# A change to a kernel

A Trainium2 kernel in raw Bass. Each change is traced through the code before it is run; then its result is given, and at the end why.

## The inputs

From the reference program:

~~~python
D_MODEL = 2048
BATCH = 1
SEQ = 256
DEPTH = 2
N_MIXERS = 2
N_HEADS = 16
HEAD_DIM = D_MODEL // N_HEADS
DSA_KV_HEADS = 4
DSA_GROUP = N_HEADS // DSA_KV_HEADS
IDX_HEADS = 16
IDX_DIM = 128
TOPK_MAX = 256
Q_BLOCK = 128
D_FF = 5632
CONV_WIDTH = 3
ROPE_THETA = 10000.0
NORM_EPS = 1e-6
N_A_LAYERS = (DEPTH + 1) // 2
N_B_LAYERS = DEPTH // 2
DSA_Q_COLS = N_HEADS * HEAD_DIM
DSA_KV_COLS = DSA_KV_HEADS * HEAD_DIM
DSA_QI_COLS = IDX_HEADS * IDX_DIM
DSA_KI_COLS = IDX_DIM
DSA_WI_COLS = IDX_HEADS
DSA_IN_COLS = DSA_Q_COLS + 2 * DSA_KV_COLS + DSA_QI_COLS + DSA_KI_COLS + DSA_WI_COLS
kernel_name = "hybrid_stickbreaking_dsa_convffn"
_drawn_inputs = setup_inputs
def setup_inputs(seed: int = 0) -> dict:
    key = jax.random.key(seed)
    ks = jax.random.split(key, 16)
    f32 = jnp.float32
    def nrm(k, shape, fan_in):
        return jax.random.normal(k, shape, f32) * (fan_in ** -0.5)
    def gain(k, shape):
        return 1.0 + 0.02 * jax.random.normal(k, shape, f32)
    return {
        "x": jax.random.normal(ks[0], (BATCH, SEQ, D_MODEL), f32),
        "attn_norm_g": gain(ks[1], (DEPTH, D_MODEL)),
        "ffn_norm_g": gain(ks[2], (DEPTH, D_MODEL)),
        "sb_w_qkv": nrm(ks[3], (N_A_LAYERS, D_MODEL, 3 * N_HEADS * HEAD_DIM), D_MODEL),
        "sb_w_o": nrm(ks[4], (N_A_LAYERS, N_HEADS * HEAD_DIM, D_MODEL), N_HEADS * HEAD_DIM),
        "dsa_w_in": nrm(ks[5], (N_B_LAYERS, D_MODEL, DSA_IN_COLS), D_MODEL),
        "dsa_q_norm_g": gain(ks[6], (N_B_LAYERS, HEAD_DIM)),
        "dsa_k_norm_g": gain(ks[7], (N_B_LAYERS, HEAD_DIM)),
        "dsa_ik_norm_g": gain(ks[8], (N_B_LAYERS, IDX_DIM)),
        "dsa_w_o": nrm(ks[9], (N_B_LAYERS, N_HEADS * HEAD_DIM, D_MODEL), N_HEADS * HEAD_DIM),
        "ffn_w_up": nrm(ks[10], (DEPTH, D_MODEL, 2 * D_FF), D_MODEL),
        "ffn_conv_w": nrm(ks[11], (DEPTH, CONV_WIDTH, 2 * D_FF), CONV_WIDTH),
        "ffn_conv_b": 0.01 * jax.random.normal(ks[12], (DEPTH, 2 * D_FF), f32),
        "ffn_w_down": nrm(ks[13], (DEPTH, D_FF, D_MODEL), D_FF),
    }
def setup_inputs(seed=0):
    import zlib
    import numpy as np
    out = dict(_drawn_inputs(seed))
    spreads = {}
    factors = {'dsa_q_norm_g': 8.0, 'dsa_k_norm_g': 8.0, 'dsa_ik_norm_g': 3.512, 'ffn_conv_b': 3.808}
    for name, (base, spread) in spreads.items():
        noise = np.random.default_rng([zlib.crc32(name.encode()), seed]).standard_normal(out[name].shape)
        drawn = base * np.exp(spread * noise) if base else spread * noise
        out[name] = __import__('jax').numpy.asarray(drawn.astype(out[name].dtype))
    for name, factor in factors.items():
        out[name] = (out[name] * factor).astype(out[name].dtype)
    return out
~~~

## The kernel

This version passes the check below. Parts that the changes do not touch are left out, as marked.

~~~python
from contextlib import ExitStack
import numpy as np
import concourse.bass as bass
from concourse import mybir
F32 = mybir.dt.float32
F32R = mybir.dt.float32r
ALU = mybir.AluOpType
ACT = mybir.ActivationFunctionType
AX = mybir.AxisListType
P = 128
D = 2048
T = 256
KT = D // P
# ... lines 14 to 21 left out
EPS = 1e-6
# ... lines 23 to 28 left out
WO = 4 * 8
# ... lines 30 to 39 left out
BASE_WO = (QKV0, L1_Q + 4 * PAIRS)
NPIECES = BASE_WO[1] + WO + UP + DN
GROUPS = 4 + 2 * UPG + 4
V_GAIN = 0
V_CONV = 4 * KT
V_DSA = V_CONV + 2 * UPG * 32
# ... lines 46 to 51 stand in the diff
            return to.enter_context(nc.sbuf_tensor(name, shape, dt))
        def sem(name):
            return ctx.enter_context(nc.semaphore(name))
        psum = ctx.enter_context(nc.psum_tensor("psum", [P, 8, 512], F32))
# ... lines 56 to 58 left out
        xres = sb("xres", [P, KT, T])
        xg = sb("xg", [P, KT, 2 * T], F32R)
        vecs = sb("vecs", [P, NV + 1])
        avg_d = sb("avg_d", [P, P])
        rs = sb("rs", [P, T + 2])
        part = sb("part", [P, 4, T])
        upad = sb("upad", [P, 4, T + 2])
        conv = sb("conv", [P, 4, T])
        gates = sb("gates", [P, 4, T])
# ... lines 68 to 71 left out
        cst = sb("cst", [P, NC], F32, att_ctx)
        idr = sb("idr", [P, P], F32R, att_ctx)
        with ExitStack() as l0:
            sbm_r = sb("sbm_r", [P, P], F32R, l0)
            rsq = sb("rsq", [P, T], F32, l0)
            tq = sb("tq", [P, 2, T], F32, l0)
            tk = sb("tk", [P, 2, T], F32, l0)
            q0 = sb("q0", [P, 2, T], F32, l0)
            k0 = sb("k0", [P, 2, T], F32, l0)
# ... lines 81 to 93 stand in the diff
        k_all = sb("k_all", [P, KVH, T], F32, l1)
        ki = sb("ki", [P, T], F32, l1)
        tu = sb("tu", [P, 2, T], F32, l1)
# ... lines 97 to 119 left out
        wi_s = sb("wi_s", [P, 2, NH], F32, l1)
        rcs = sb("rcs", [P, 2], F32, l1)
        raw_full = [sem(f"raw_full{s}") for s in range(RING)]
# ... lines 123 to 131 stand in the diff
        ub_copied, up_scaled, tap0, tap1, tap2 = sem("ub_copied"), sem("up_scaled"), sem("tap0"), sem("tap1"), sem("tap2")
        silu_ready, gated, h_hi, h_ready = sem("silu_ready"), sem("gated"), sem("h_hi"), sem("h_ready")
        up_sum = sem("up_sum")
        qb_copied, kb_copied, q_sum, k_sum = sem("qb_copied"), sem("kb_copied"), sem("q_sum"), sem("k_sum")
        q_scaled, k_scaled, q_hi, k_hi = sem("q_scaled"), sem("k_scaled"), sem("q_hi"), sem("k_hi")
        q_ready, k_ready, v_hi, v_ready = sem("q_ready"), sem("k_ready"), sem("v_hi"), sem("v_ready")
        sp_sum, sp_hi, aw_exp, aw_hi = sem("sp_sum"), sem("sp_hi"), sem("aw_exp"), sem("aw_hi")
        z_ready, az_ready, e_ready, l_ready, sp_ready = (sem(n) for n in ("z_ready", "az_ready", "e_ready", "l_ready", "sp_ready"))
        la_ready, a_ready, o_ready = sem("la_ready"), sem("a_ready"), sem("o_ready")
        att_hi, att_ready = sem("att_hi"), sem("att_ready")
        v1_ready, vcur_ready = sem("v1_ready"), sem("vcur_ready")
        tables_ready = sem("tables_ready")
        wi_copied, wi_sum, wi_turned, rcs_s, wis_ready = (sem(n) for n in ("wi_copied", "wi_sum", "wi_turned", "rcs_s", "wis_ready"))
        rb_copied, rb_sum, rb_u, rb_sq = sem("rb_copied"), sem("rb_sum"), sem("rb_u"), sem("rb_sq")
        ms_ready, ln_ready, rsn_ready = sem("ms_ready"), sem("ln_ready"), sem("rsn_ready")
        terms, roped, qr_ready = sem("terms"), sem("roped"), sem("qr_ready")
        lg_ready, rl_ready, sc_half, sc_ready = sem("lg_ready"), sem("rl_ready"), sem("sc_half"), sem("sc_ready")
        topk_s, early_zero = sem("topk_step"), sem("early_zero")
        s_ready, mx_ready, nm_ready, p_ready, rc_ready, pn_ready = (sem(n) for n in ("s_ready", "mx_ready", "nm_ready", "p_ready", "rc_ready", "pn_ready"))
        tr_ready, pt_ready, av_ready = sem("tr_ready"), sem("pt_ready"), sem("av_ready")
        wg = w_all.rearrange("n p k -> p n k")
        tri, neg_one = cst[:, C_TRI:C_TRI + P], cst[:, C_ONE:C_ONE + P]
# ... lines 154 to 161 stand in the diff
            return vecs[:, bass.ds(V_GAIN + m * KT + tile, 1)]
        def times(i, n):
            return 0 if i is None else i * n
        block = ctx.enter_context(nc.Block())
        @block.sync
# ... lines 167 to 172 stand in the diff
                    sp_q.wait_ge(lo_ready, i * RING + s + 1)
                    sp_q.dma_start(raw[:, s, :], wg[:, bass.ds(i * RING + RING + s, 1), :]).then_inc(raw_full[s], 16)
# ... lines 175 to 187 stand in the diff
                if c >= NPIECES:
                    return
                act.wait_ge(raw_full[c % RING], times(i, 16 * per // RING) + 16 * (c // RING + 1))
                if c >= RING or i is not None:
# ... lines 192 to 211 stand in the diff
                    act.wait_ge(x_ready, group)
                act.copy(part[:, :, :], psum[:, bank0:bank0 + 4, T:2 * T]).then_inc(b_copied, 1)
            def out_groups(base, per, m, e0=0, tail=None, head=None):
                for g in range(4):
                    for e in range(e0 if g == 0 else 0, per):
                        if head and g == 0:
                            head(e)
                        split(base + g * per + e + RING)
                        if tail and g == 0:
# ... lines 221 to 235 stand in the diff
                    act.wait_ge(gains_in, 16)
                norm(0, g)
            def l0_ab(j):
# ... lines 239 to 249 stand in the diff
            def l0_pair(j, i, per, first):
                for e in range(12):
                    split((0 if i is not None else 12 * j) + e + RING, i, per)
# ... lines 253 to 259 stand in the diff
                        l0_out(j - 1)
                    if e == 3:
                        act.wait_ge(piece_used, n0 + 4)
                        if not first:
                            act.wait_ge(q_ready, j)
                        act.copy(tq[:, :, :], psum[:, 0:2, T:2 * T]).then_inc(qb_copied, 1)
                    if e == 7:
                        act.wait_ge(piece_used, n0 + 8)
# ... lines 268 to 274 stand in the diff
                                act.wait_ge(z_ready, j)
                            act.copy(dst[:, :, 0, :], src[:, :, :]).then_inc(done, 1)
                    if e == 9:
# ... lines 278 to 293 stand in the diff
                        act.wait_ge(rs_ready, 1)
# ... lines 295 to 305 stand in the diff
            def l0_tail(e):
                if e == 1:
                    l0_ab(PAIRS - 1)
# ... lines 309 to 311 left out
            def conv_scalars(layer, i, val, k, j):
                return vecs[:, bass.ds(V_CONV + layer * UPG * 32 + times(i, 32) + val * 16 + k * 4 + j, 1)]
            def up_slot(layer, i, e, base):
                val = int(e >= 15)
                u = 2 * UPG * layer + 2 * i + val
                f = UPG * layer + i
                if e in (7, 15):
                    act.wait_ge(piece_used, base + 16 * i + e + 1)
                    act.copy(part[:, :, :], psum[:, 4 * val:4 * val + 4, T:2 * T]).then_inc(ub_copied, 1)
                if e in (8, 16):
                    act.wait_ge(up_scaled, u + 1)
                    for k in range(4):
                        last = act.activation(conv[:, k, :], upad[:, k, 0:T], ACT.Identity,
                                              scale=conv_scalars(layer, i, val, k, 0), bias=conv_scalars(layer, i, val, k, 3))
                    last.then_inc(tap0, 1)
                if e == 10:
                    act.wait_ge(tap2, u + 1)
                    act.activation(gates[:, :, :], conv[:, :, :], ACT.Silu).then_inc(silu_ready, 1)
                if e == 19:
                    act.wait_ge(gated, f + 1)
                    act.copy(hid[:, bass.ds(4 * i, 4), 0:T], gates[:, :, :]).then_inc(h_hi, 1)
            def mlp_layer(layer):
                base = BASE_WO[layer] + WO
                m = 1 + 2 * layer
                for e in range(7):
                    split(base + e + RING)
                    if e == 0:
                        norm(m, 3)
# ... lines 340 to 347 stand in the diff
                        up_slot(layer, i, e, base)
                out_groups(base + UP, FT // 2, 2 + 2 * layer, 7)
            mlp_layer(0)
            act.dma_start(cst[:, :], consts_in[:, 0:NC]).then_inc(cst_in, 16)
            def evac_index(B, bank0, last_piece):
                act.wait_ge(piece_used, last_piece + 1)
# ... lines 354 to 356 left out
                act.copy(tu[:, :, TI:T], psum[:, bank0:bank0 + 2, n:2 * n]).then_inc(rb_copied, 1)
            def evac(B, bank0, nh, last_piece, nb):
                act.wait_ge(piece_used, last_piece + 1)
                act.wait_ge(qr_ready, B)
                act.copy(tu[:, 0:nh, :], psum[:, bank0:bank0 + nh, T:2 * T]).then_inc(rb_copied, 1)
                if nb is not None:
                    act.wait_ge(rb_u, nb + 1)
                    act.activation(usq[:, 0:nh, :], tu[:, 0:nh, :], ACT.Square).then_inc(rb_sq, 1)
            def norm_scale(nh, nb):
                act.wait_ge(ms_ready, nb + 1)
                act.activation(rsn[:, 0:nh, :], psum[:, 5, 0:nh * T].rearrange("p (h t) -> p h t", h=nh), ACT.Ln, bias=eps_ap).then_inc(ln_ready, 1)
                act.wait_ge(ln_ready, nb + 1)
                act.activation(rsn[:, 0:nh, :], rsn[:, 0:nh, :], ACT.Exp, scale=-0.5).then_inc(rsn_ready, 1)
# ... lines 370 to 381 left out
            def prt_copy(t):
                act.wait_ge(tr_ready, t + 1)
                act.copy(prt[:, :, :], psum[:, 6:8, 0:384]).then_inc(pt_ready, 1)
            def out_hi(t):
                act.wait_ge(av_ready, t + 1)
                act.copy(att[:, bass.ds(2 * t, 2), 0:T], psum[:, 4, :].rearrange("p (h t) -> p h t", h=2)).then_inc(att_hi, 1)
            def set_v(g):
                act.copy(v_cur[:, :, :], v_all[:, :, bass.ds(g * P, P)]).then_inc(vcur_ready, 1)
            for e in range(4):
                split(L1_QI0 + e + RING)
                if e == 0:
                    norm(2, 3)
                    act.wait_ge(cst_in, 32)
                    act.copy(idr[:, :], ident).then_inc(id_ready, 1)
# ... lines 396 to 403 left out
            act.wait_ge(piece_used, L1_KI + 4)
            act.copy(wi_t[:, :], psum[:, 3, T:2 * T]).then_inc(wi_copied, 1)
# ... lines 406 to 433 left out
            act.wait_ge(piece_used, L1_V + 8)
# ... lines 435 to 463 left out
        def _(dve):
            def split(c, i=None, per=0):
                if c >= NPIECES:
# ... lines 467 to 472 stand in the diff
                    split(g)
                for k in range(4):
# ... lines 475 to 486 stand in the diff
                dve.wait_ge(acc_free, GROUPS * (o // 8) + (4 + 2 * UPG) * (o // 4 % 2) + g + 1)
                dve.tensor_tensor(xres[:, 4 * g:4 * g + 4, :], xres[:, 4 * g:4 * g + 4, :], part[:, :, :], ALU.add).then_inc(x_ready, 1)
            def out_groups(base, per, m, e0=0, tail=None, head=None):
                for g in range(4):
                    for e in range(e0 if g == 0 else 0, per):
                        if head and g == 0:
                            head(e)
                        split(base + g * per + e + RING)
                        if tail and g == 0:
# ... lines 496 to 502 stand in the diff
            def l0_out(j):
                dve.wait_ge(att_hi, j + 1)
                dst = att[:, bass.ds(2 * j, 2), :]
                dve.tensor_tensor(dst[:, :, T:2 * T], psum[:, 7, :].rearrange("p (h t) -> p h t", h=2), f32(dst[:, :, 0:T]),
# ... lines 507 to 520 stand in the diff
                        dve.wait_ge(rsq_ready, 1)
                    if e == 1 and not first:
                        l0_aw_lo(j - 1)
                    if e == 3 and not first:
                        l0_out(j - 1)
                    for at_e, b_done, tmp, summed, scale, dst, done, bank in (
                            (3, qb_copied, tq, q_sum, rsq[:, :], q0, q_scaled, 0), (7, kb_copied, tk, k_sum, rs[:, 0:T], k0, k_scaled, 2)):
# ... lines 528 to 546 stand in the diff
                                                            in1=f32(v_hl[:, st, 0, :]), op0=ALU.mult, op1=ALU.subtract)
                        last.then_inc(v_ready, 1)
            l0_pair(0, None, 0, True)
# ... lines 550 to 557 left out
            def conv_scalars(layer, i, val, k, j):
                return vecs[:, bass.ds(V_CONV + layer * UPG * 32 + times(i, 32) + val * 16 + k * 4 + j, 1)]
            def up_slot(layer, i, e):
                val = int(e >= 15)
                u = 2 * UPG * layer + 2 * i + val
                f = UPG * layer + i
                if e in (7, 15):
                    dve.wait_ge(ub_copied, u + 1)
                    dve.tensor_tensor(part[:, :, :], psum[:, 4 * val:4 * val + 4, 0:T], part[:, :, :], ALU.add).then_inc(acc_free, 1)
                    dve.wait_ge(acc_free, GROUPS * layer + 4 + 2 * i + val + 1)
                    dve.tensor_tensor(upad[:, :, 2:T + 2], part[:, :, :], over_heads(rs[:, 0:T], 4), ALU.mult).then_inc(up_scaled, 1)
                if e in (9, 17):
                    dve.wait_ge(tap0, u + 1)
                    for j, done in ((1, tap1), (2, tap2)):
# ... lines 572 to 574 left out
                        last.then_inc(done, 1)
                        dve.wait_ge(done, u + 1)
                if e == 18:
                    dve.wait_ge(silu_ready, f + 1)
                    dve.tensor_tensor(gates[:, :, :], gates[:, :, :], conv[:, :, :], ALU.mult).then_inc(gated, 1)
                if e == 20:
                    dve.wait_ge(h_hi, f + 1)
                    dst = hid[:, bass.ds(4 * i, 4), :]
                    dve.tensor_tensor(dst[:, :, T:2 * T], gates[:, :, :], f32(dst[:, :, 0:T]), ALU.subtract).then_inc(h_ready, 1)
            def mlp_layer(layer):
                base = BASE_WO[layer] + WO
                m = 1 + 2 * layer
                if layer == 0:
                    dve.wait_ge(pads_zero, 1)
                    dve.wait_ge(vecs_in_s, 16)
                for e in range(7):
# ... lines 591 to 593 left out
                    if e == 4:
                        recip(m)
                        dve.wait_ge(rs_ready, m + 1)
# ... lines 597 to 602 left out
            def evac_index(B, bank0):
                n = T - TI
                dve.wait_ge(rb_copied, B + 1)
                dve.tensor_tensor(tu[:, :, TI:T], psum[:, bank0:bank0 + 2, 0:n], tu[:, :, TI:T], ALU.add).then_inc(rb_sum, 1)
# ... lines 607 to 639 left out
            def rope_prev(B, kind, nb=None, parts=(0, 1)):
                if kind == "ki":
                    rope(B, 1, nb, rope_c[:, 2, :], rope_s[:, 2, :], ki[:, :].unsqueeze(1))
                elif kind == "qi":
                    first = isinstance(B, int) and B == 0
# ... lines 645 to 705 left out
            def out_lo(t):
                dve.wait_ge(att_hi, PAIRS + t + 1)
                dst = att[:, bass.ds(2 * t, 2), :]
# ... lines 709 to 745 left out
            dve.tensor_tensor(wi_t[:, :], psum[:, 3, 0:T], wi_t[:, :], ALU.add).then_inc(wi_sum, 1)
# ... lines 747 to 799 left out
            def l1_tail(e):
                if e in (0, 1):
                    rope_prev(18, "q", 10, (e,))
                if e == 2:
                    out_lo(6)
                if e == 5:
# ... lines 806 to 825 stand in the diff
                n = T - TI
                for ct in range(2):
                    out2 = psum[:, bank0 + ct, 0:2 * n].rearrange("p (a t) -> p a t", a=2)
                    for kk in range(4):
                        w = slice(kk * 256 + ct * P, kk * 256 + (ct + 1) * P)
                        both = xg[:, k0_ + kk, :].rearrange("p (a t) -> p a t", a=2)[:, :, TI:T]
                        mm(out2, w_hi[:, s, w], both, first and kk == 0)
                        last = mm(psum[:, bank0 + ct, 0:n], w_lo[:, s, w], xg[:, k0_ + kk, TI:T])
                last.then_inc(piece_used, 1)
            def proj_tokens(c, i, per, places, kts, k0_, cols, first):
                pe.wait_ge(lo_ready, times(i, per) + c + 1)
                s = c % RING
                for kk in range(kts):
                    w = slice(kk * cols, (kk + 1) * cols)
                    for th in range(2):
                        k = k0_ + kk
                        new = first and kk == 0 and places[th][1]
                        x_hi, x_lo = xg[:, k, th * P:(th + 1) * P], xg[:, k, T + th * P:T + (th + 1) * P]
                        mm(places[th][0], x_hi, w_hi[:, s, w], new)
                        mm(places[th][0], x_hi, w_lo[:, s, w])
# ... lines 846 to 859 stand in the diff
                    n = GROUPS * layer + n0 + g
                    if g >= 2 or n0:
                        pe.wait_ge(acc_free, n - 1)
# ... lines 863 to 869 stand in the diff
                pe.wait_ge(q_ready, j + 1)
                pe.wait_ge(k_ready, j + 1)
# ... lines 872 to 892 stand in the diff
                pe.wait_ge(v_ready, j + 1)
                if not (isinstance(j, int) and j == 0):
# ... lines 895 to 918 stand in the diff
                    if e == 9:
# ... lines 920 to 925 stand in the diff
            def l0_tail(e):
                if e == 1:
                    l0_tri(PAIRS - 1)
                if e == 3:
                    l0_av(PAIRS - 1)
            def wo0_ready(e):
                if e == 0:
                    pe.wait_ge(k_ready, PAIRS)
                pe.wait_ge(att_ready, e + 1)
            out_groups(BASE_WO[0], 0, 8, att, 0, wo0_ready, l0_tail)
            def up_body(layer, i, fi, base, m):
                for e in range(16):
# ... lines 938 to 944 stand in the diff
                    if m is not None and e == 4:
                        pe.wait_ge(acc_free, GROUPS * layer + 4)
                        stat(m, 4)
            def mlp_layer(layer):
                base = BASE_WO[layer] + WO
                up_body(layer, 0, None, base, 1 + 2 * layer)
                with pe.Fori(1, UPG) as i:
                    up_body(layer, i, i, base, None)
                out_groups(base + UP, layer, FT // 2, hid, 4 + 2 * UPG,
                           lambda e: pe.wait_ge(h_ready, UPG * layer + e // 2 + 1))
            mlp_layer(0)
            def mean_squares(nh, nb):
# ... lines 957 to 959 left out
                mm(psum[:, 5, 0:nh * T], avg_h, usq[:, 0:nh, :], True).then_inc(ms_ready, 1)
# ... lines 961 to 994 left out
            def values(t, n_v):
# ... lines 996 to 1000 left out
                mm(o[:, :, P:T], v_cur[:, 1, :], prt[:, :, T:384]).then_inc(av_ready, 1)
            def block1(B, i, per, par, prev_nh, prev_nb, t_log, t_score, g_score, t_tr, n_v, base):
# ... lines 1003 to 1010 left out
                for e in range(4):
                    if index:
                        proj_index(base + e, i, per, 2 * par, 4 * e, e == 0)
                    else:
                        proj(base + e, i, per, 2 * par, xg, 4, 4 * e, 256, e == 0)
# ... lines 1016 to 1021 left out
                    if e == 3:
                        if t_log is not None:
                            logits(t_log)
                        if t_tr is not None:
                            values(t_tr, n_v)
                        if t_score is not None:
# ... lines 1028 to 1034 stand in the diff
                if e == 0:
                    pe.wait_ge(acc_free, GROUPS)
                    stat(2, 4)
# ... lines 1038 to 1091 left out
def kernel(x, attn_norm_g, ffn_norm_g, sb_w_qkv, sb_w_o, dsa_w_in, dsa_q_norm_g, dsa_k_norm_g, dsa_ik_norm_g, dsa_w_o,
# ... lines 1093 to 1102 left out
    q, k, v, qi, kk, wi = np.split(win, np.cumsum([D, kv, kv, D, P]), axis=1)
# ... lines 1104 to 1118 left out
    vecs = np.concatenate(gains + [taps, np.stack(dsa, axis=1), np.full((P, 1), EPS, np.float32)], axis=1)
# ... lines 1120 to 1133 left out
~~~

## The check

Each version is built for the chip and then run in the instruction-level simulator with its race detector on. The run must end, and the outputs must be finite and agree with the reference within bounds. A version can fail by a data race, a semaphore race, a deadlock, NaN or inf, wrong values, a read of memory that it has not written, or a refusal by the build. The simulator fills memory that was never written with NaN and refuses most reads of bytes that still belong to an earlier tile.

## Change 1, to the kernel above

~~~diff
--- before.py
+++ after.py
@@ -46,6 +46,8 @@
 NV = V_DSA + 3
 C_TRI, C_ONE, C_AVG, C_ID, C_SBM, C_CM, C_COS, C_SIN = 0, 128, 256, 384, 512, 640, 1024, 1280
 NC = 1536
+ZN = 2 * (T + P)
+Z1 = 2 * T
 def build(nc, x_in, w_all, vecs_in, consts_in, out):
     with ExitStack() as ctx:
         def sb(name, shape, dt=F32, to=ctx):
@@ -81,13 +83,13 @@
             q_hl = sb("q_hl", [P, 2, 2, T], F32R, l0)
             k_hl = sb("k_hl", [P, 2, 2, T], F32R, l0)
             v_hl = sb("v_hl", [P, 2, 2, T], F32R, l0)
-            sp_hl = sb("sp_hl", [P, 2, 2, 384], F32R, l0)
-            aw_hl = sb("aw_hl", [P, 2, 2, 384], F32R, l0)
+            sp_hl = sb("sp_hl", [P, 2, ZN], F32R, l0)
+            aw_hl = sb("aw_hl", [P, 2, ZN], F32R, l0)
             tri_r = sb("tri_r", [P, P], F32R, l0)
             neg_r = sb("neg_r", [P, P], F32R, l0)
-            az = sb("az", [P, 2, 384], F32, l0)
-            sp = sb("sp", [P, 2, 384], F32, l0)
-            aw = sb("aw", [P, 2, 384], F32, l0)
+            az = sb("az", [P, ZN], F32, l0)
+            sp = sb("sp", [P, ZN], F32, l0)
+            aw = sb("aw", [P, ZN], F32, l0)
         l1 = att_ctx
         v_all = sb("v_all", [P, 2, 512], F32, l1)
         v_cur = sb("v_cur", [P, 2, P], F32, l1)
@@ -123,9 +125,10 @@
         hi_ready, lo_ready, piece_used = sem("hi_ready"), sem("lo_ready"), sem("piece_used")
         gains_in, vecs_in_s, avg_in, cst_in = sem("gains_loaded"), sem("vecs_loaded"), sem("avg_loaded"), sem("cst_loaded")
         x_loaded = [sem(f"x_loaded{g}") for g in range(4)]
-        stored, pads_zero, ones_set = sem("stored"), sem("pads_zero"), sem("ones_set")
+        stored, pads_zero, ones_set, warm_set = sem("stored"), sem("pads_zero"), sem("ones_set"), sem("warm_set")
+        xg_tile, col_done, tail_sum, tail_ready, tail_stored = sem("xg_tile"), sem("col_done"), sem("tail_sum"), sem("tail_ready"), sem("tail_stored")
         acc_free, b_copied = sem("acc_free"), sem("b_copied")
-        x_ready, sq_ready, sqsum_ready = sem("x_ready"), sem("sq_ready"), sem("sqsum_ready")
+        x_ready, sq_ready, sqsum_ready, fold_ready = sem("x_ready"), sem("sq_ready"), sem("sqsum_ready"), sem("fold_ready")
         xhi_ready, xg_ready = sem("xhi_ready"), sem("xg_ready")
         stat_ready, root_ready, rs_ready = sem("stat_ready"), sem("root_ready"), sem("rs_ready")
         rsq_ready, id_ready = sem("rsq_ready"), sem("id_ready")
@@ -154,8 +157,10 @@
         avg_h, ident = cst[:, C_AVG:C_AVG + P], cst[:, C_ID:C_ID + P]
         cmask = cst[:, C_CM:C_CM + 384]
         cos_t, sin_t = cst[:, C_COS:C_COS + T], cst[:, C_SIN:C_SIN + T]
+        z_all = psum[:, 5:7, :].rearrange("p b c -> p (b c)")[:, 0:ZN]
         THREE = ((0, 0), (0, 1), (1, 0))
         at, width = (0, 128), (128, 256)
+        early_sq = gates[:, :, :], conv[:, :, :], part[:, :, :], upad[:, :, 2:T + 2]
         def f32(ap):
             return ap.bitcast(F32)
         def gain(m, tile):
@@ -167,6 +172,8 @@
         def _(sp_q):
             for n in range(RING):
                 sp_q.dma_start(raw[:, n, :], wg[:, n, :]).then_inc(raw_full[n], 16)
+                sp_q.dma_start(xres[:, 4 * n:4 * n + 4, :], x_in[:, 4 * n:4 * n + 4, :]).then_inc(x_loaded[n], 16)
+            sp_q.dma_start(avg_d[:, :], consts_in[:, NC:NC + P]).then_inc(avg_in, 16)
             loops = (NPIECES - RING) // RING
             with sp_q.Fori(0, loops) as i:
                 for s in range(RING):
@@ -175,13 +182,18 @@
             for n in range(RING * (loops + 1), NPIECES):
                 sp_q.wait_ge(lo_ready, n - RING + 1)
                 sp_q.dma_start(raw[:, n % RING, :], wg[:, n, :]).then_inc(raw_full[n % RING], 16)
+            for ct in range(4):
+                sp_q.wait_ge(tail_ready, ct + 1)
+                sp_q.dma_start(out[:, 12 + ct, :], xres[:, 12 + ct, :]).then_inc(tail_stored, 16)
+            sp_q.wait_ge(tail_stored, 64)
         @block.gpsimd
         def _(pool):
+            pool.memset(part[:, 0:2, :], 0.0).then_inc(warm_set, 1)
             pool.memset(upad[:, :, 0:2], 0.0).then_inc(pads_zero, 1)
-            for g in range(4):
+            for g in range(3):
                 pool.wait_ge(x_ready, 12 + g + 1)
                 pool.dma_start(out[:, 4 * g:4 * g + 4, :], xres[:, 4 * g:4 * g + 4, :]).then_inc(stored, 16)
-            pool.wait_ge(stored, 64)
+            pool.wait_ge(stored, 48)
         @block.scalar
         def _(act):
             def split(c, i=None, per=0):
@@ -192,20 +204,21 @@
                     act.wait_ge(piece_used, times(i, per) + c - RING + 1)
                 act.copy(w_hi[:, c % RING, :], raw[:, c % RING, :]).then_inc(hi_ready, 1)
             def norm(m, g):
-                n = 4 * m + g
                 if m == 0:
                     split(g)
                     act.wait_ge(x_loaded[g], 16)
                 else:
-                    act.wait_ge(x_ready, n - 4 + 1)
+                    act.wait_ge(x_ready, 4 * (m - 1) + g + 1)
                 for k in range(4):
                     act.activation(xg[:, 4 * g + k, 0:T], xres[:, 4 * g + k, :], ACT.Copy, scale=gain(m, 4 * g + k)).then_inc(xhi_ready, 1)
-                if not (m == 0 and g == 0):
-                    act.wait_ge(sqsum_ready, n)
-                act.activation(conv[:, :, :], xres[:, 4 * g:4 * g + 4, :], ACT.Square).then_inc(sq_ready, 1)
+                if m:
+                    if g > 1:
+                        act.wait_ge(sqsum_ready, 3 * m + g - 1)
+                    act.activation(conv[:, :, :] if g else gates[:, :, :], xres[:, 4 * g:4 * g + 4, :], ACT.Square).then_inc(sq_ready, 1)
             def root(m, bank):
                 act.wait_ge(stat_ready, m + 1)
-                act.activation(rs[:, :], psum[:, bank, 0:T + 2], ACT.Sqrt, bias=eps_ap).then_inc(root_ready, 1)
+                n = T + 2 if m % 2 == 0 else T
+                act.activation(rs[:, 0:n], psum[:, bank, 0:n], ACT.Sqrt, bias=eps_ap).then_inc(root_ready, 1)
             def copy_b(group, bank0, last_piece):
                 act.wait_ge(piece_used, last_piece + 1)
                 if group:
@@ -221,15 +234,10 @@
                             tail(e)
                         if g and e == 0 and m < 4:
                             norm(m, g - 1)
-                    copy_b(4 * (m - 1) + g, 4 * (g % 2), base + g * per + per - 1)
+                    if m < 4 or g < 3:
+                        copy_b(4 * (m - 1) + g, 4 * (g % 2), base + g * per + per - 1)
             eps_ap = vecs[:, NV:NV + 1]
             act.dma_start(vecs[:, 0:V_CONV], vecs_in[:, 0:V_CONV]).then_inc(gains_in, 16)
-            act.dma_start(xres[:, 0:4, :], x_in[:, 0:4, :]).then_inc(x_loaded[0], 16)
-            for g in range(1, 4):
-                act.dma_start(xres[:, 4 * g:4 * g + 4, :], x_in[:, 4 * g:4 * g + 4, :]).then_inc(x_loaded[g], 16)
-            act.dma_start(avg_d[:, :], consts_in[:, NC:NC + P]).then_inc(avg_in, 16)
-            act.dma_start(vecs[:, V_CONV:], vecs_in[:, V_CONV:]).then_inc(vecs_in_s, 16)
-            act.dma_start(cst[:, :], consts_in[:, 0:NC]).then_inc(cst_in, 16)
             act.preload_act_table_set("natural_log_exp_and_others")
             for g in range(4):
                 if g == 0:
@@ -239,11 +247,11 @@
                 act.wait_ge(la_ready, j + 1)
                 if not isinstance(j, int) or j > 0:
                     act.wait_ge(a_ready, j)
-                act.activation(aw[:, :, :], psum[:, 5:7, 0:384], ACT.Exp).then_inc(aw_exp, 1)
+                act.activation(aw[:, :], z_all, ACT.Exp).then_inc(aw_exp, 1)
                 act.wait_ge(aw_exp, j + 1)
                 if not isinstance(j, int) or j > 0:
                     act.wait_ge(o_ready, j)
-                act.copy(aw_hl[:, :, 0, :], aw[:, :, :]).then_inc(aw_hi, 1)
+                act.copy(aw_hl[:, 0, :], aw[:, :]).then_inc(aw_hi, 1)
             def l0_out(j):
                 act.wait_ge(o_ready, j + 1)
                 act.copy(att[:, bass.ds(2 * j, 2), 0:T], psum[:, 7, :].rearrange("p (h t) -> p h t", h=2)).then_inc(att_hi, 1)
@@ -253,7 +261,20 @@
                     n0 = 12 * j
                     if e == 1 and not first:
                         l0_ab(j - 1)
-                    if e == 2 and first:
+                    if e == 0 and first:
+                        act.dma_start(cst[:, :], consts_in[:, 0:NC]).then_inc(cst_in, 16)
+                        act.dma_start(vecs[:, V_CONV:], vecs_in[:, V_CONV:]).then_inc(vecs_in_s, 16)
+                    if e < 2 and first:
+                        for g in (2 * e, 2 * e + 1):
+                            act.activation(early_sq[g], xres[:, 4 * g:4 * g + 4, :], ACT.Square).then_inc(sq_ready, 1)
+                    if e == 4 and first:
+                        act.wait_ge(cst_in, 16)
+                        act.copy(idr[:, :], ident)
+                        act.copy(tri_r[:, :], tri)
+                        act.copy(neg_r[:, :], neg_one)
+                        act.copy(sbm_r[:, :], cst[:, C_SBM:C_SBM + P]).then_inc(id_ready, 1)
+                    if e == 6 and first:
+                        act.wait_ge(vecs_in_s, 16)
                         root(0, 7)
                         act.preload_act_table_set("natural_log_exp_and_others")
                     if e == 3 and not first:
@@ -268,7 +289,7 @@
                         if not first:
                             act.wait_ge(k_ready, j)
                         act.copy(tk[:, :, :], psum[:, 2:4, T:2 * T]).then_inc(kb_copied, 1)
-                    for at_e, scaled, src, dst, done in ((4, q_scaled, q0, q_hl, q_hi), (8, k_scaled, k0, k_hl, k_hi)):
+                    for at_e, scaled, src, dst, done in ((7 if first else 4, q_scaled, q0, q_hl, q_hi), (8, k_scaled, k0, k_hl, k_hi)):
                         if e == at_e:
                             act.wait_ge(scaled, j + 1)
                             if not first:
@@ -278,16 +299,16 @@
                         act.wait_ge(z_ready, j + 1)
                         if not first:
                             act.wait_ge(sp_sum, j)
-                        act.activation(az[:, :, :], psum[:, 5:7, 0:384], ACT.Abs).then_inc(az_ready, 1)
+                        act.activation(az[:, :], z_all, ACT.Abs).then_inc(az_ready, 1)
                         act.wait_ge(az_ready, j + 1)
-                        act.activation(az[:, :, :], az[:, :, :], ACT.Exp, scale=-1.0).then_inc(e_ready, 1)
+                        act.activation(az[:, :], az[:, :], ACT.Exp, scale=-1.0).then_inc(e_ready, 1)
                         act.wait_ge(e_ready, j + 1)
-                        act.activation(az[:, :, :], az[:, :, :], ACT.Ln, bias=1.0).then_inc(l_ready, 1)
+                        act.activation(az[:, :], az[:, :], ACT.Ln, bias=1.0).then_inc(l_ready, 1)
                     if e == 11:
                         act.wait_ge(sp_sum, j + 1)
                         if not first:
                             act.wait_ge(la_ready, j)
-                        act.copy(sp_hl[:, :, 0, :], sp[:, :, :]).then_inc(sp_hi, 1)
+                        act.copy(sp_hl[:, 0, :], sp[:, :]).then_inc(sp_hi, 1)
                         act.wait_ge(piece_used, n0 + 12)
                         if not first:
                             act.wait_ge(o_ready, j)
@@ -295,11 +316,6 @@
                         for st in range(2):
                             last = act.activation(v_hl[:, st, 0, :], psum[:, 4, st * T:(st + 1) * T], ACT.Copy, scale=rs[:, T + st:T + st + 1])
                         last.then_inc(v_hi, 1)
-            act.wait_ge(cst_in, 16)
-            act.copy(idr[:, :], ident)
-            act.copy(tri_r[:, :], tri)
-            act.copy(neg_r[:, :], neg_one)
-            act.copy(sbm_r[:, :], cst[:, C_SBM:C_SBM + P]).then_inc(id_ready, 1)
             l0_pair(0, None, 0, True)
             with act.Fori(1, PAIRS) as i:
                 l0_pair(i, i, 12, False)
@@ -340,8 +356,6 @@
                     if e == 4:
                         root(m, 4)
                         act.preload_act_table_set("silu_and_others")
-                if layer == 0:
-                    act.wait_ge(vecs_in_s, 16)
                 with act.Fori(0, UPG) as i:
                     for e in range(7, 23):
                         split(base + e + RING, i, 16)
@@ -467,6 +481,11 @@
                     return
                 dve.wait_ge(hi_ready, times(i, per) + c + 1)
                 dve.tensor_tensor(w_lo[:, c % RING, :], raw[:, c % RING, :], f32(w_hi[:, c % RING, :]), ALU.subtract).then_inc(lo_ready, 1)
+            def fold(m):
+                dve.wait_ge(sqsum_ready, 3 * m + 3)
+                dve.tensor_tensor(gates[:, 0:2, :], gates[:, 0:2, :], gates[:, 2:4, :], ALU.add).then_inc(fold_ready, 1)
+                dve.wait_ge(fold_ready, 2 * m + 1)
+                dve.tensor_tensor(gates[:, 0, :], gates[:, 0, :], gates[:, 1, :], ALU.add).then_inc(fold_ready, 1)
             def norm(m, g):
                 n = 4 * m + g
                 if m == 0:
@@ -475,12 +494,26 @@
                     dve.wait_ge(xhi_ready, 4 * n + k + 1)
                     last = dve.scalar_tensor_tensor(out=xg[:, 4 * g + k, T:2 * T], in0=xres[:, 4 * g + k, :], scalar=gain(m, 4 * g + k),
                                                     in1=f32(xg[:, 4 * g + k, 0:T]), op0=ALU.mult, op1=ALU.subtract)
-                last.then_inc(xg_ready, 1)
-                dve.wait_ge(sq_ready, n + 1)
-                dve.tensor_reduce(gates[:, g, :], conv[:, :, :].rearrange("p k t -> p t k"), AX.X, ALU.add).then_inc(sqsum_ready, 1)
+                    if n == 0:
+                        last.then_inc(xg_tile, 1)
+                if n:
+                    last.then_inc(xg_ready, 1)
+                if m and g:
+                    dve.wait_ge(sq_ready, n + 1)
+                    if g > 1:
+                        dve.wait_ge(sqsum_ready, 3 * m + g - 1)
+                    dve.tensor_tensor(gates[:, :, :], gates[:, :, :], conv[:, :, :], ALU.add).then_inc(sqsum_ready, 1)
+                if m and g == 3:
+                    fold(m)
+            def early_sums(g):
+                dve.wait_ge(sq_ready, g + 1)
+                if g > 1:
+                    dve.wait_ge(sqsum_ready, g - 1)
+                dve.tensor_tensor(gates[:, :, :], gates[:, :, :], early_sq[g], ALU.add).then_inc(sqsum_ready, 1)
             def recip(m):
+                n = T + 2 if m % 2 == 0 else T
                 dve.wait_ge(root_ready, m + 1)
-                dve.reciprocal(rs[:, :], rs[:, :]).then_inc(rs_ready, 1)
+                dve.reciprocal(rs[:, 0:n], rs[:, 0:n]).then_inc(rs_ready, 1)
             def add_group(o, g, bank0):
                 dve.wait_ge(b_copied, o + 1)
                 dve.tensor_tensor(part[:, :, :], psum[:, bank0:bank0 + 4, 0:T], part[:, :, :], ALU.add).then_inc(acc_free, 1)
@@ -496,7 +529,14 @@
                             tail(e)
                         if g and e == 1 and m < 4:
                             norm(m, g - 1)
-                    add_group(4 * (m - 1) + g, g, 4 * (g % 2))
+                    if m < 4 or g < 3:
+                        add_group(4 * (m - 1) + g, g, 4 * (g % 2))
+            def add_last():
+                for ct in range(4):
+                    dve.wait_ge(col_done, ct + 1)
+                    dve.tensor_tensor(part[:, ct, :], psum[:, 4 + ct, 0:T], xres[:, 12 + ct, :], ALU.add).then_inc(tail_sum, 1)
+                    dve.wait_ge(tail_sum, ct + 1)
+                    dve.tensor_tensor(xres[:, 12 + ct, :], psum[:, 4 + ct, T:2 * T], part[:, ct, :], ALU.add).then_inc(tail_ready, 1)
             dve.wait_ge(gains_in, 16)
             for g in range(4):
                 norm(0, g)
@@ -507,14 +547,19 @@
                                   ALU.subtract).then_inc(att_ready, 1)
             def l0_aw_lo(j):
                 dve.wait_ge(aw_hi, j + 1)
-                dve.tensor_tensor(aw_hl[:, :, 1, :], aw[:, :, :], f32(aw_hl[:, :, 0, :]), ALU.subtract).then_inc(a_ready, 1)
+                dve.tensor_tensor(aw_hl[:, 1, :], aw[:, :], f32(aw_hl[:, 0, :]), ALU.subtract).then_inc(a_ready, 1)
             def over_heads(ap, n=2):
                 return ap.unsqueeze(1).to_broadcast([P, n, T])
             def l0_pair(j, i, per, first):
                 n0 = None if i is not None else 12 * j
                 for e in range(12):
                     split((0 if i is not None else 12 * j) + e + RING, i, per)
-                    if e == 2 and first:
+                    if e in (1, 2) and first:
+                        early_sums(e)
+                    if e == 3 and first:
+                        early_sums(3)
+                        fold(0)
+                    if e == 6 and first:
                         recip(0)
                         dve.wait_ge(rs_ready, 1)
                         dve.tensor_scalar(rsq[:, :], rs[:, 0:T], ATT_SCALE, None, ALU.mult).then_inc(rsq_ready, 1)
@@ -528,19 +573,20 @@
                         if e == at_e:
                             dve.wait_ge(b_done, j + 1)
                             dve.tensor_tensor(tmp[:, :, :], psum[:, bank:bank + 2, 0:T], tmp[:, :, :], ALU.add).then_inc(summed, 1)
+                        if e == (6 if first and at_e == 3 else at_e):
                             dve.wait_ge(summed, j + 1)
                             dve.tensor_tensor(dst[:, :, :], tmp[:, :, :], over_heads(scale), ALU.mult).then_inc(done, 1)
-                    for at_e, hi, src, dst, done in ((5, q_hi, q0, q_hl, q_ready), (8, k_hi, k0, k_hl, k_ready)):
+                    for at_e, hi, src, dst, done in ((7 if first else 5, q_hi, q0, q_hl, q_ready), (8, k_hi, k0, k_hl, k_ready)):
                         if e == at_e:
                             dve.wait_ge(hi, j + 1)
                             dve.tensor_tensor(dst[:, :, 1, :], src[:, :, :], f32(dst[:, :, 0, :]), ALU.subtract).then_inc(done, 1)
                     if e == 10:
                         dve.wait_ge(l_ready, j + 1)
-                        dve.scalar_tensor_tensor(out=sp[:, :, :], in0=psum[:, 5:7, 0:384], scalar=0.0, in1=az[:, :, :],
+                        dve.scalar_tensor_tensor(out=sp[:, :], in0=z_all, scalar=0.0, in1=az[:, :],
                                                  op0=ALU.max, op1=ALU.add).then_inc(sp_sum, 1)
                     if e == 11:
                         dve.wait_ge(sp_hi, j + 1)
-                        dve.tensor_tensor(sp_hl[:, :, 1, :], sp[:, :, :], f32(sp_hl[:, :, 0, :]), ALU.subtract).then_inc(sp_ready, 1)
+                        dve.tensor_tensor(sp_hl[:, 1, :], sp[:, :], f32(sp_hl[:, 0, :]), ALU.subtract).then_inc(sp_ready, 1)
                         dve.wait_ge(v_hi, j + 1)
                         for st in range(2):
                             last = dve.scalar_tensor_tensor(out=v_hl[:, st, 1, :], in0=psum[:, 4, st * T:(st + 1) * T], scalar=rs[:, T + st:T + st + 1],
@@ -806,20 +852,26 @@
                     out_lo(7)
             out_groups(BASE_WO[1], 8, 3, 0, l1_tail, l1_head)
             mlp_layer(1)
+            add_last()
         @block.tensor
         def _(pe):
             def mm(o, lhsT, rhs, start=False):
                 return pe.matmul(o, lhsT, rhs, start=start, stop=True, skip_group_check=True)
-            def proj(c, i, per, bank0, act_in, kts, k0_, cols, first):
+            def proj(c, i, per, bank0, act_in, kts, k0_, cols, first, by_tile=False, by_col=False):
                 pe.wait_ge(lo_ready, times(i, per) + c + 1)
                 s = c % RING
                 for ct in range(cols // P):
                     for kk in range(kts):
                         w = slice(kk * cols + ct * P, kk * cols + (ct + 1) * P)
                         k = k0_ + kk
+                        if by_tile and ct == 0:
+                            pe.wait_ge(xg_tile, kk + 1)
                         mm(psum[:, bank0 + ct, :], w_hi[:, s, w], act_in[:, k, :], first and kk == 0)
                         last = mm(psum[:, bank0 + ct, 0:T], w_lo[:, s, w], act_in[:, k, 0:T])
-                last.then_inc(piece_used, 1)
+                    if by_col:
+                        last.then_inc(col_done, 1)
+                if not by_col:
+                    last.then_inc(piece_used, 1)
             def proj_index(c, i, per, bank0, k0_, first):
                 pe.wait_ge(lo_ready, times(i, per) + c + 1)
                 s = c % RING
@@ -846,14 +898,13 @@
                         last = mm(places[th][0], x_lo, w_hi[:, s, w])
                 last.then_inc(piece_used, 1)
             def stat(m, bank):
-                pe.wait_ge(sqsum_ready, 4 * (m + 1))
+                pe.wait_ge(fold_ready, 2 * (m + 1))
                 if m == 0:
                     pe.wait_ge(avg_in, 16)
-                for g in range(4):
-                    mm(psum[:, bank, 0:T], avg_d[:, :], gates[:, g, :], g == 0)
-                for th in range(2):
-                    for g in range(4):
-                        last = mm(psum[:, bank, T + th:T + th + 1], gates[:, g, th * P:(th + 1) * P], avg_d[:, 0:1])
+                last = mm(psum[:, bank, 0:T], avg_d[:, :], gates[:, 0, :], True)
+                if m % 2 == 0:
+                    for th in range(2):
+                        last = mm(psum[:, bank, T + th:T + th + 1], gates[:, 0, th * P:(th + 1) * P], avg_d[:, 0:1])
                 last.then_inc(stat_ready, 1)
             def out_groups(base, layer, per, src, n0, ready, tail=None):
                 for g in range(4):
@@ -863,7 +914,8 @@
                     for e in range(per):
                         if g == 0:
                             ready(e)
-                        proj(base + g * per + e, None, 0, 4 * (g % 2), src, 2, 2 * e, 512, e == 0)
+                        final = layer and n0 and g == 3 and e == per - 1
+                        proj(base + g * per + e, None, 0, 4 * (g % 2), src, 2, 2 * e, 512, e == 0, by_col=final)
                         if tail and g == 0:
                             tail(e)
             def l0_logits(j):
@@ -872,21 +924,20 @@
                 if not (isinstance(j, int) and j == 0):
                     pe.wait_ge(a_ready, j)
                 for h in range(2):
-                    b = 5 + h
                     for n, (kp, qp) in enumerate(THREE):
-                        mm(psum[:, b, 0:T], k_hl[:, h, kp, 0:P], q_hl[:, h, qp, :], n == 0)
-                        mm(psum[:, b, T:384], k_hl[:, h, kp, P:T], q_hl[:, h, qp, P:T])
-                    mm(psum[:, b, 0:P], idr[:, :], sbm_r[:, :])
-                    last = mm(psum[:, b, T:384], idr[:, :], sbm_r[:, :])
-                last.then_inc(z_ready, 1)
+                        new = h == 0 and n == 0
+                        mm(psum[:, 5, h * T:(h + 1) * T], k_hl[:, h, kp, 0:P], q_hl[:, h, qp, :], new)
+                        mm(psum[:, 6, h * P:(h + 1) * P], k_hl[:, h, kp, P:T], q_hl[:, h, qp, P:T], new)
+                mask = sbm_r[:, :].unsqueeze(1).to_broadcast([P, 2, P])
+                mm(psum[:, 5, :].rearrange("p (h t) -> p h t", h=2)[:, :, 0:P], idr[:, :], mask)
+                mm(psum[:, 6, 0:T].rearrange("p (h t) -> p h t", h=2), idr[:, :], mask).then_inc(z_ready, 1)
             def l0_tri(j):
                 pe.wait_ge(sp_ready, j + 1)
-                for h in range(2):
-                    b = 5 + h
-                    for part_ in range(2):
-                        mm(psum[:, b, 0:T], tri_r[:, :], sp_hl[:, h, part_, 0:T])
-                        mm(psum[:, b, P:T], neg_r[:, :], sp_hl[:, h, part_, T:384])
-                        last = mm(psum[:, b, T:384], tri_r[:, :], sp_hl[:, h, part_, T:384])
+                late = psum[:, 5, :].rearrange("p (h t) -> p h t", h=2)[:, :, P:T]
+                for part_ in range(2):
+                    mm(psum[:, 5, :], tri_r[:, :], sp_hl[:, part_, 0:Z1])
+                    mm(late, neg_r[:, :], sp_hl[:, part_, Z1:ZN].rearrange("p (h t) -> p h t", h=2))
+                    last = mm(psum[:, 6, 0:T], tri_r[:, :], sp_hl[:, part_, Z1:ZN])
                 last.then_inc(la_ready, 1)
             def l0_av(j):
                 pe.wait_ge(a_ready, j + 1)
@@ -895,24 +946,25 @@
                     pe.wait_ge(att_ready, j)
                 for h in range(2):
                     for n, (vp, ap) in enumerate(THREE):
-                        mm(psum[:, 7, h * T:(h + 1) * T], v_hl[:, 0, vp, h * P:(h + 1) * P], aw_hl[:, h, ap, 0:T], h == 0 and n == 0)
-                        last = mm(psum[:, 7, h * T + P:(h + 1) * T], v_hl[:, 1, vp, h * P:(h + 1) * P], aw_hl[:, h, ap, T:384])
+                        mm(psum[:, 7, h * T:(h + 1) * T], v_hl[:, 0, vp, h * P:(h + 1) * P], aw_hl[:, ap, h * T:(h + 1) * T], h == 0 and n == 0)
+                        last = mm(psum[:, 7, h * T + P:(h + 1) * T], v_hl[:, 1, vp, h * P:(h + 1) * P],
+                                  aw_hl[:, ap, Z1 + h * P:Z1 + (h + 1) * P])
                 last.then_inc(o_ready, 1)
             def l0_pair(j, i, per, first):
                 c0 = 0 if i is not None else 12 * j
                 for e in range(12):
                     kind, q = e // 4, e % 4
-                    if first and kind == 0:
-                        pe.wait_ge(xg_ready, q + 1)
+                    if first and kind == 0 and q:
+                        pe.wait_ge(xg_ready, q)
                     if q == 0 and not first:
                         pe.wait_ge((q_ready, k_ready, v_ready)[kind], j)
                     if kind < 2:
-                        proj(c0 + e, i, per, 2 * kind, xg, 4, 4 * q, 256, q == 0)
+                        proj(c0 + e, i, per, 2 * kind, xg, 4, 4 * q, 256, q == 0, by_tile=first and e == 0)
                     else:
                         proj_tokens(c0 + e, i, per, ((psum[:, 4, 0:T], True), (psum[:, 4, T:2 * T], False)), 4, 4 * q, 256, q == 0)
                     if e == 1 and not first:
                         l0_tri(j - 1)
-                    if e == 2 and first:
+                    if e == 6 and first:
                         stat(0, 7)
                     if e == 3 and not first:
                         l0_av(j - 1)
@@ -920,6 +972,9 @@
                         if first:
                             pe.wait_ge(id_ready, 1)
                         l0_logits(j)
+            pe.wait_ge(warm_set, 1)
+            for n in range(7):
+                mm(psum[:, 7, 0:T], part[:, 0, 0:P], part[:, 1, :], True)
             l0_pair(0, None, 0, True)
             with pe.Fori(1, PAIRS) as i:
                 l0_pair(i, i, 12, False)
@@ -938,7 +993,7 @@
                     if e % 8 == 0:
                         pe.wait_ge(acc_free, GROUPS * layer + 3 + 2 * i + e // 8)
                     if m is not None and e < 8 and e % 2 == 0:
-                        pe.wait_ge(xg_ready, 4 * m + e // 2 + 1)
+                        pe.wait_ge(xg_ready, 4 * m + e // 2)
                     if m is not None and e == 8:
                         pe.wait_ge(root_ready, m + 1)
                     proj(base + e, fi, 16, 4 * (e // 8), xg, 2, 2 * (e % 8), 512, e % 8 == 0)
@@ -1028,7 +1083,7 @@
                             scores(t_score, g_score)
             pe.wait_ge(acc_free, GROUPS - 1)
             for e in range(4):
-                pe.wait_ge(xg_ready, 8 + e + 1)
+                pe.wait_ge(xg_ready, 8 + e)
                 proj_index(L1_QI0 + e, None, 0, 0, 4 * e, e == 0)
             for e in range(4):
                 proj(L1_KI + e, None, 0, 2 + e // 2, xg, 8, 8 * (e % 2), P, e % 2 == 0)
~~~

### Trace

1. The hunks in order.
   - ZN = 768 and Z1 = 512 are added; sp_hl, aw_hl, az, sp and aw become flat at unchanged size.
   - New semaphores: warm_set, xg_tile, col_done, tail_sum, tail_ready, tail_stored, fold_ready.
   - z_all views PSUM banks 5 and 6; early_sq names gates, conv, part and upad columns 2 on.
   - SP takes over the xres and avg_d loads, and stores tiles 12 to 15.
   - Pool zeroes part rows 0 and 1 and stores three groups.
   - ACT: norm, root, a skipped copy_b, later cst and vecs loads, early squares, and id/tri/neg/sbm copies moved to e == 4.
   - DVE: fold, early_sums, shorter recip, add_last, first-pair q work moved to e 6 and 7.
   - PE: by_tile and by_col in proj, smaller stat, two-head logits, tri and av, warm matmuls, xg_ready counts lowered by one.

2. Loads. SP issues x group n on its own x_loaded[n], and norm(0, g) indexes four groups, so the ring has four slots. avg_d still posts avg_in, which stat(0) awaits. eps_ap lies in the tail of vecs, now loaded from e == 0; is it read early? `act.wait_ge(vecs_in_s, 16)` precedes root(0, 7) at e == 6. The later mlp wait on ACT is therefore redundant, and DVE keeps its own.

3. xg_ready counts. For n == 0 the k loop posts xg_tile four times and xg_ready nothing; n = 1..15 post one each, so the count after group n is n. PE waits q for q = 1..3, 4*m + e//2 (4..7 for m = 1) and 8 + e. Each equals its n. Piece 0 waits for xg_tile 1..4 in ct 0, and ct 1 follows in PE order. DVE posts only after xhi_ready, so the hi half is covered as well.

4. Early squares. ACT at e = 0 writes gates and conv, at e = 1 part and upad. DVE early_sums(1) waits sq_ready 2 and posts sqsum 1; (2) waits 3 and sqsum 1; (3) waits 4 and sqsum 2. fold(0) waits 3, posts fold 1, waits it, posts 2. stat(0) waits 2. Could ACT overwrite part while a warm matmul reads it? ACT's split(5) at e = 1 first waits piece_used 2, posted by PE after the warm matmuls; the Trainium skill says matmuls start and complete in program order. Pool's zeros come before PE through warm_set, so the warm operands are written, finite and ordered before ACT.

5. upad. Pool writes columns 0:2, and ACT writes columns 2:258 with no wait on pads_zero. Do they meet? Per row k the bytes are 0..7 against 8 onward of 1032, so they are disjoint. DVE still waits pads_zero before the convolution path, and ACT reads the pads only after up_scaled.

6. Squares for m >= 1. ACT g = 0 writes gates, g = 1 conv; g = 2 waits sqsum 3m+1, g = 3 waits 3m+2. DVE adds at g = 1, 2, 3 give exactly 3m+1, 3m+2, 3m+3. For m = 1, gates was last read by stat(0), which root(0) awaited. For m = 2, the last reader is DVE's h work in the MLP, and the x_ready waited for comes from later DVE instructions. For m = 3, root(2) covers stat(2). conv is older still.

7. stat. The first matmul starts on bank 7 (or 4), clearing bits over the bank; columns T and T+1 then find clear bits and overwrite. For m = 1 and 3 those columns are not written, and root and recip take only T columns. The printed MLP uses rs[:, 0:T]. For m = 0 and 2 all 258 are made, as v needs.

8. First-pair schedule, looking for a cycle.
   - ACT e = 3 needs piece_used 4.
   - DVE e = 3 finishes fold and sums q.
   - ACT e = 4 waits cst_in, issued at e = 0.
   - PE piece 6 needs lo_ready 7, given by DVE e = 2, then stat(0).
   - ACT e = 6 needs piece_used 7, then stat_ready.
   - DVE e = 6 needs hi_ready 11, which ACT gave before root, then root_ready, then posts q_scaled.
   - ACT e = 7 copies k before waiting q_scaled; DVE e = 7 takes kb_copied first, then q_hi.
   - k_hi and the lo half follow at e = 8; PE logits at e = 9 wait q_ready, k_ready and id_ready.

   No wait points forward. Bank 7 is reused by l0_av only behind a_ready, which comes after root.

9. Logits layout. Bank 5 holds h0 at 0:256 and h1 at 256:512; bank 6 holds h0 at 0:128 and h1 at 128:256. Does the second head lose its start? new is true only for h = 0, n = 0 in each bank; the Trainium skill says a start clears bits across the whole 2 KiB bank, so h1's first write overwrites and later ones add. No second start wipes h0. The mask goes on bank 5 columns 0:128 and 256:384 and on bank 6 columns 0:256, the same diagonal blocks as before. The stride-0 moving operand is a read, 256 columns in all.

10. Tri and av. tri over sp_hl[0:512] fills bank 5; neg with [512:768] as two 128 blocks lands on columns 128:256 and 384:512; tri with [512:768] lands on bank 6. This is the old sum per head. aw_hl slices h*256 and 512 + h*128 match z_all. z_all[0:768] is exactly those written columns, so no NaN is read. N = 512 fits one bank. PE enters behind sp_ready, after ACT's Abs and DVE's max have read; the next logits wait a_ready j.

11. Last group. final is true only for layer 1, nonzero n0, g = 3, last e. Columns ct = 0..3 post col_done 1..4 instead of piece_used. Who needed that piece_used? Only the copy_b now skipped by `m < 4 or g < 3`; the last split waits NPIECES-4. DVE forms part = psum lo + xres, waits tail_sum, then xres = psum hi + part, one PSUM input each. PE may be in bank 5 while DVE reads bank 4; these are separate banks.

12. part in add_last: DVE's xres addition for group 14 reads part with no direct wait before part[:, 0, :] is rewritten. Is that read finished? Group 3's DVE splits follow it and post lo_ready; PE waits on those before col_done. DVE is strict FIFO per the Trainium skill, so the chain orders it. ACT copies no more into part.

13. Stores. Pool waits x_ready 13, 14, 15 and stored 48; SP waits tail_ready 1..4 and only the full 64 of tail_stored. Groups 12 to 14 do post x_ready 13 to 15. Nothing printed waits for 16.

14. Every suspicion closed. The riskiest accesses are ACT's early square into part, closed by split(5)'s piece_used wait, and the single start per logits bank, closed by the whole-bank clear. Residual doubt sits in the interleaved upad columns. The forecast is a pass.

Verdict before the run: it passes the check (chance of passing: 87 in 100).

### Result

The version passed the check.

## Why change 1 passed

A near version failed with a semaphore race:

~~~text
SemaphoreRace: SP (I-109) increments semaphore 115:stored from 48 to 64 and is not ordered after Pool (I-11102)'s wait for it >= 48, which can be met by Pool (I-122) (incremented it to 16), Pool (I-124) (incremented it to 32), Pool (I-126) (incremented it to 48) and also by Pool (I-124) (incremented it to 32), Pool (I-126) (incremented it to 48) and this update: on hardware the wait may pass after either.
~~~

From that version to this one:

~~~diff
--- before.py
+++ after.py
@@ -127,5 +127,5 @@
         x_loaded = [sem(f"x_loaded{g}") for g in range(4)]
         stored, pads_zero, ones_set, warm_set = sem("stored"), sem("pads_zero"), sem("ones_set"), sem("warm_set")
-        xg_tile, col_done, tail_sum, tail_ready = sem("xg_tile"), sem("col_done"), sem("tail_sum"), sem("tail_ready")
+        xg_tile, col_done, tail_sum, tail_ready, tail_stored = sem("xg_tile"), sem("col_done"), sem("tail_sum"), sem("tail_ready"), sem("tail_stored")
         acc_free, b_copied = sem("acc_free"), sem("b_copied")
         x_ready, sq_ready, sqsum_ready, fold_ready = sem("x_ready"), sem("sq_ready"), sem("sqsum_ready"), sem("fold_ready")
@@ -185,6 +185,6 @@
             for ct in range(4):
                 sp_q.wait_ge(tail_ready, ct + 1)
-                sp_q.dma_start(out[:, 12 + ct, :], xres[:, 12 + ct, :]).then_inc(stored, 16)
-            sp_q.wait_ge(stored, 112)
+                sp_q.dma_start(out[:, 12 + ct, :], xres[:, 12 + ct, :]).then_inc(tail_stored, 16)
+            sp_q.wait_ge(tail_stored, 64)
         @block.gpsimd
         def _(pool):
@@ -194,4 +194,5 @@
                 pool.wait_ge(x_ready, 12 + g + 1)
                 pool.dma_start(out[:, 4 * g:4 * g + 4, :], xres[:, 4 * g:4 * g + 4, :]).then_inc(stored, 16)
+            pool.wait_ge(stored, 48)
         @block.scalar
         def _(act):
~~~

The easiest place to break is the end, where two queues now store the result. Pool stores three groups on `stored` and waits 48, which is 3 × 16. SP stores four tiles with `.then_inc(tail_stored, 16)` and waits 64, which is 4 × 16. Each semaphore has one issuing queue and one printed wait, and that wait asks for the full total, so no smaller set of increments can meet it.

The near version sent SP's stores to `stored` as well, with `sp_q.wait_ge(stored, 112)`. The message shows Pool's wait for 48 could be met by Pool's 16, 32 and 48, or by two Pool stores plus SP's I-109. Nothing orders SP's increment after that wait or after all three of Pool's increments, so reaching 48 would not show that Pool's three stores had landed. That rule comes from the message; the Trainium skill's DMA page gives the same warning about DMAs in flight that share one semaphore. The wait the message calls I-11102 is not among the near version's printed lines; it was likely added by the builder at the end.

In the other risky places, `new = h == 0 and n == 0` gives each logits bank one start, and `by_col` gives the last piece its own `col_done`.

The trace in hindsight. Step 13 decided it: it gives Pool "stored 48" and SP "only the full 64 of tail_stored", and both recount correctly. It did not ask why two names are needed, so the near version's hazard was closed by correct counts without being named.

The other counts also hold: `split(5)` waits for `piece_used` 2, `split(6)` gives `lo_ready` 7, `xg_ready` equals n after group n, and the last split waits NPIECES-4.

The pass settles, for the simulator, step 14's doubt about the interleaved `upad` columns. Step 2 inferred four ring slots, because the line defining RING is left out, and step 11 relied on the layer 1 call of PE's `out_groups`, which is also left out. A run on a chip: not run.

To carry over. When a change moves some of the output stores to a second queue, give each queue's stores a semaphore of their own and let its completion wait ask for their full total, as here; on a semaphore shared by the two queues, unordered stores of one queue can satisfy the other's wait if it asks for less than the total of both.
